# A change to a kernel

A Trainium2 kernel in raw Bass. Each change is traced through the code before it is run; then its result is given, and at the end why.

## The inputs

From the reference program:

~~~python
D_MODEL = 1024
BATCH = 1
SEQ = 512
DEPTH = 2
N_A = DEPTH // 2
N_B = DEPTH - N_A
N_HEADS = 16
HEAD_DIM = D_MODEL // N_HEADS
D_FF = 4 * D_MODEL
CONV_W = 3
Q_BLOCK = 128
N_MOD = 6
EPS = 1e-6
kernel_name = "yoco_shortconv_fox_adaln_trunk"
_drawn_inputs = setup_inputs
def setup_inputs(seed: int = 0) -> dict:
    key = jax.random.key(seed)
    ks = jax.random.split(key, 24)
    D, H, hd, FF = D_MODEL, N_HEADS, HEAD_DIM, D_FF
    nrm = lambda k, shape, s: jax.random.normal(k, shape, jnp.float32) * s
    gain = lambda k, shape: 1.0 + 0.05 * jax.random.normal(k, shape, jnp.float32)
    return {
        "x": nrm(ks[0], (BATCH, SEQ, D), 1.0),
        "c": nrm(ks[1], (BATCH, D), 1.0),
        "ada_w": nrm(ks[2], (DEPTH, D, N_MOD * D), 0.5 * D ** -0.5),
        "ada_b": nrm(ks[3], (DEPTH, N_MOD * D), 0.1),
        "norm_mix_g": gain(ks[4], (DEPTH, D)),
        "norm_mlp_g": gain(ks[5], (DEPTH, D)),
        "sc_w_in": nrm(ks[6], (N_A, D, 3 * D), D ** -0.5),
        "sc_conv": nrm(ks[7], (N_A, CONV_W, D), CONV_W ** -0.5),
        "sc_w_out": nrm(ks[8], (N_A, D, D), D ** -0.5),
        "kv_norm_g": gain(ks[9], (D,)),
        "w_kv": nrm(ks[10], (D, 2 * D), D ** -0.5),
        "k_norm_g": gain(ks[11], (hd,)),
        "w_f": nrm(ks[12], (D, H), 0.5 * D ** -0.5),
        "b_f": jax.random.uniform(ks[13], (H,), jnp.float32, 1.0, 6.0),
        "q_w": nrm(ks[14], (N_B, D, D), D ** -0.5),
        "q_norm_g": gain(ks[15], (N_B, hd)),
        "o_w": nrm(ks[16], (N_B, D, D), D ** -0.5),
        "mlp_w1": nrm(ks[17], (DEPTH, D, FF), D ** -0.5),
        "mlp_w2": nrm(ks[18], (DEPTH, FF, D), FF ** -0.5),
    }
def setup_inputs(seed=0):
    import zlib
    import numpy as np
    out = dict(_drawn_inputs(seed))
    spreads = {}
    factors = {'kv_norm_g': 8.0, 'k_norm_g': 8.0, 'w_f': 8.0, 'q_norm_g': 8.0}
    for name, (base, spread) in spreads.items():
        noise = np.random.default_rng([zlib.crc32(name.encode()), seed]).standard_normal(out[name].shape)
        drawn = base * np.exp(spread * noise) if base else spread * noise
        out[name] = __import__('jax').numpy.asarray(drawn.astype(out[name].dtype))
    for name, factor in factors.items():
        out[name] = (out[name] * factor).astype(out[name].dtype)
    return out
~~~

## The kernel

This version passes the check below. Parts that the changes do not touch are left out, as marked.

~~~python
from contextlib import ExitStack
import concourse.bass as bass
from concourse import mybir
F32 = mybir.dt.float32
F32R = mybir.dt.float32r
BF16 = mybir.dt.bfloat16
ALU = mybir.AluOpType
ACT = mybir.ActivationFunctionType
AX_X = mybir.AxisListType.X
P = 128
D = 1024
T = 512
KT = D // P
TT = T // P
FF = 4 * D
CH = FF // D
HEADS = 16
HD = D // HEADS
# ... lines 19 to 41 left out
G_SLOT = {"a11": 0, "s1": 1, "a12": 2, "a22": 3}
SUM_SLOT = {"s2": 0, "s3": 1, "s4": 2}
REGION_AFTER_LAST = [0, 1, 4, 5, 2, 3, 6, 7]
LAST_BANKS = [7, 0]
GROUP = 4
# ... lines 47 to 52 stand in the diff
KVQ_ORDER = [("k", 0), ("v", 0), ("k", 1), ("q", 0), ("q", 1), ("v", 1)]
KVQ_ORDER += [(kind, j) for j in range(2, KT) for kind in "kqv"]
BLOCK_OF = {name: KVQ + n for n, name in enumerate(KVQ_ORDER)}
NORM_ORDER = [(kind, j) for j in range(KT) for kind in "kq"]
NORM_OF = {name: n for n, name in enumerate(NORM_ORDER)}
# ... lines 58 to 75 left out
def yoco_trunk(nc, x_in, c_in, ada_w, ada_b, norm_mix_g, norm_mlp_g, sc_w_in, sc_conv, sc_w_out,
# ... lines 77 to 80 left out
    def size(shape, dt):
        n = 2 if dt == BF16 else 4
        for s in shape[1:]:
            n *= s
        return -(-n // 64) * 64
# ... lines 86 to 93 left out
    def stacked(offset, specs):
        made = []
        for name, shape, dt in specs:
            made.append(at(name, shape, dt, offset))
            offset += size(shape, dt)
        return made
# ... lines 100 to 102 left out
    h_hi, h_lo = stacked(region_h, [("h_hi", act3, F32R), ("h_lo", act3, F32R)])
    region_g = region(2 * size(act3, F32))
    g_hi, g_lo = stacked(region_g, [("g_hi", act3, F32R), ("g_lo", act3, F32R)])
    ada_first, = stacked(region_g, [("ada_first", [P, ADA_SLOTS, KT, 2, P], F32)])
# ... lines 107 to 118 left out
    x_rows, = stacked(region_kv, [("x_rows", [P, TT, D], F32)])
# ... lines 120 to 128 left out
    x_rms_last, = stacked(region_kv + 2 * size([P, 2, 2, T], F32) + 2 * size([P, PT_BLOCKS, P], F32),
                          [("x_rms_last", [P, T], F32)])
    region_w = region(2 * size([P, GROUP, KT, P], F32))
    region_vp = region(size([P, TT, 4, HD], F32))
# ... lines 133 to 138 left out
    region_qk = region(2 * size([P, 2, T], F32))
    ta, ty = stacked(region_qk, [("ta", [P, 2, T], F32), ("ty", [P, 2, T], F32)])
    qk, = stacked(region_qk, [("qk", [P, 2, 2, T], F32R)])
    region_tb = region(size([P, 2, T], F32))
    tb, = stacked(region_tb, [("tb", [P, 2, T], F32)])
    first_sq_hi, = stacked(region_tb, [("first_sq_hi", [P, T], F32R)])
    sq_lo, = stacked(region_tb + size([P, T], F32), [("sq_lo", [P, T], F32R)])
    region_tc = region(size([P, 2, T], F32))
    tc, = stacked(region_tc, [("tc", [P, 2, T], F32)])
    sq_hi, = stacked(region_tc + size([P, T], F32), [("sq_hi", [P, T], F32R)])
    region_tv = region(size([P, T], F32))
# ... lines 150 to 156 left out
    assert top[0] == region_tv + size([P, 2, T], F32)
    ident = new("ident", [P, P], F32)
    ones = new("ones", [P, P], F32)
    v_parts, = stacked(region_vp, [("v_parts", [P, TT, 4, HD], F32R)])
    spare_lo, = stacked(region_vp, [("spare_lo", [P, 1, KT, P], F32R)])
    spare_raw, = stacked(region_vp, [("spare_raw", [P, 1, KT, P], F32)])
# ... lines 163 to 168 stand in the diff
    cols = new("cols", [P, ROWS], F32)
    ada_bias = new("ada_bias", [P, 2 * NMOD * KT], F32)
    mod = new("mod", [P, 2 * NMOD * KT], F32)
    gains = new("gains", [P, 4, KT], F32)
    c_act = new("c_act", [P, KT], F32)
# ... lines 174 to 186 left out
    g_places = [(region_tb, region_kv + 2 * size(w2_shape, F32)), (region_vp, region_qk)]
# ... lines 188 to 194 left out
    gs_lo, = stacked(region_g + size([P, 2, 2, 2, T], F32) + size([P, 2, T], F32), [("gs_lo", sum_shape, F32R)])
# ... lines 196 to 214 left out
    with ExitStack() as ctx:
        banks = ctx.enter_context(nc.psum_tensor("bank", [P, 8, T], F32))
        bank = [banks[:, i, :] for i in range(8)]
        def sem(name):
            return ctx.enter_context(nc.semaphore(name))
# ... lines 220 to 223 left out
        ada_in = [[sem(f"ada_in{s}{half}") for half in range(2)] for s in range(ADA_SLOTS)]
# ... lines 225 to 231 left out
        raw_in = [sem(f"raw_in{s}") for s in range(GROUP)]
# ... lines 233 to 236 left out
        act_step = sem("act_step")
        vec_step = sem("vec_step")
        cols_pe = sem("cols_pe")
        cols_ok = sem("cols_ok")
# ... lines 241 to 246 stand in the diff
        ada_used = sem("ada_used")
        ada_folded = sem("ada_folded")
        acc_zero = sem("acc_zero")
        ada_turned = sem("ada_turned")
        ada_red = sem("ada_red")
        mod_ok = sem("mod_ok")
        ms_ok = sem("ms_ok")
# ... lines 254 to 256 left out
        x_ok = sem("x_ok")
# ... lines 258 to 269 left out
        hi_ok = sem("hi_ok")
        lo_ok = sem("lo_ok")
        pe_done = sem("pe_done")
        bank_free = sem("bank_free")
# ... lines 274 to 334 left out
        HALF = [slice(0, T // 2), slice(T // 2, T)]
        HALF_OUT = [slice(0, T), slice(T, 2 * T)]
        ALL = slice(0, T)
        SPLIT = 3
# ... lines 339 to 349 left out
        OWN = [slice(0, HD), slice(HD, P)]
        @block.sync
        def _(sp):
            def columns(w, c0=0):
                v = w.rearrange("(k p) n -> p k n", p=P)
                return lambda i: (v[:, :, c0 + i * P:c0 + (i + 1) * P] if isinstance(i, int)
                                  else v[:, :, bass.ds(i * P + c0, P)])
            def load_block(s, block):
                sp.dma_start(raw[:, s, :, :], block).then_inc(raw_in[s], 16)
            c_g = columns(sc_w_in[0], D)
            for t in range(TT):
                sp.dma_start(x_rows[:, t, :], x_in[0, t * P:(t + 1) * P, :]).then_inc(x_loaded[t], 16)
            ada_rows = ada_w[0].rearrange("(k p) n -> p k n", p=P)
            def ada_unit(e):
                if e >= ADA_SLOTS:
                    sp.wait_ge(ada_strip, (e - ADA_SLOTS + 1) * STRIPS)
                for half in range(2):
                    k = slice(half * STRIPS, (half + 1) * STRIPS)
                    for n in range(2):
                        c0 = n * D + e * P
                        sp.dma_start(ada_first[:, e % ADA_SLOTS, k, n, :], ada_rows[:, k, c0:c0 + P]
                                     ).then_inc(ada_in[e % ADA_SLOTS][half], 16)
            first_w = sc_w_in[0].rearrange("(k p) n -> p k n", p=P)
            for k in range(KT):
                ada_unit(k)
                sp.dma_start(first_raw[:, k, :], first_w[:, k, D:D + GROUP * P]).then_inc(
# ... lines 376 to 390 left out
            def ada_pair(s, layer, part, pair):
                rows = bass.ds(pair * 2, 2) if not isinstance(pair, int) else slice(2 * pair, 2 * pair + 2)
                at = bass.ds(part * D, D) if not isinstance(part, int) else slice(part * D, (part + 1) * D)
                sp.dma_start(ada_raw[:, s, :].rearrange("p (a c) -> p a c", a=2),
                             ada_w[layer].rearrange("(k p) n -> p k n", p=P)[:, rows, at]).then_inc(ada_more[s], 16)
            def blocks(first, n, source, ada=None):
                with sp.Fori(0, n // GROUP) as i:
                    for s in range(GROUP):
                        sp.wait_ge(pe_done, 4 * i + (first + s) - 3)
                        load_block(s, source(4 * i + s))
                        if ada and s % 2:
                            layer, part = ada
                            sp.wait_ge(ada_used, 4 * i + (first + s - 1) - 2 + 2 * KT)
                            ada_pair(s // 2, layer, part, 2 * i + s // 2)
            def one_group(first, n0, source, slot_free, ada=None):
                for s in range(GROUP):
                    sp.wait_ge(*slot_free(s))
                    load_block(s, source(n0 + s))
                    if ada and s % 2:
                        layer, part = ada
                        sp.wait_ge(ada_used, first + n0 + s - 1 - 2 + 2 * KT)
# ... lines 412 to 429 left out
            first_slots = lambda s: (lo_ok, WOUT + 6) if s == 1 else (pe_done, MLP0 + s - 3)
            def last_mlp():
                up = columns(mlp_w1[1])
                w2 = mlp_w2[1].rearrange("(k p) n -> p k n", p=P)
                def load_up(n):
                    if n < UPS:
                        sp.wait_ge(pe_done, (MLP1 if n >= GROUP else OUT + GROUP) + n - 3)
                        load_block((MLP1 + n) % GROUP, up(n))
# ... lines 438 to 447 left out
                sp.wait_ge(pe_done, OUT + 1)
# ... lines 449 to 454 left out
                for c in range(LAST):
                    n0 = GROUP * (c + 2)
                    load_up(n0)
                    load_down("b11", c + 1, "p1")
                    load_up(n0 + 1)
                    load_down("b21", c + 1, "p2")
                    load_up(n0 + 2)
# ... lines 462 to 479 stand in the diff
                sp.wait_ge(pe_done, WOUT + GROUP + s - 3)
                block = columns(sc_w_out[0])(GROUP + s)
                if s == 1:
                    sp.dma_start(spare_raw[:, 0, :, :], block).then_inc(raw_in[s], 16)
                else:
                    load_block(s, block)
                if s % 2:
                    sp.wait_ge(ada_used, WOUT + GROUP + s - 1 - 2 + 2 * KT)
                    ada_pair(s // 2, 0, 5, 2 + s // 2)
# ... lines 489 to 518 left out
            for (kind, j), b in BLOCK_OF.items():
# ... lines 520 to 530 left out
                sp.wait_ge(pe_done, b - 3)
# ... lines 532 to 538 left out
            for n in range(KT):
# ... lines 540 to 545 left out
                if n < GROUP:
                    sp.wait_ge(pe_done, OUT + n - 3)
                    load_block(n, o_block(n))
                    continue
                if n == GROUP:
                    rest_of_pair(KT - 1)
                    sp.wait_ge(pe_done, BLOCK_OF["q", KT - 1] + 1)
# ... lines 553 to 567 left out
        def _(pool):
# ... lines 569 to 605 left out
            for half in range(2):
                other, one = OWN[1 - half], OWN[1 - half].start
# ... lines 608 to 614 left out
            pool.wait_ge(lo_ok, BLOCK_OF["q", 1] + 1)
# ... lines 616 to 622 left out
        def _(pe):
            mm, turn = nc.tensor.matmul, nc.tensor.transpose
# ... lines 625 to 628 left out
            def part_of(b, s, out, hi, lo, tiles, ready=None, cols=ALL, weights=(w_hi, w_lo)):
                pe.wait_ge(lo_ok, b + 1)
                for k in tiles:
                    if ready:
                        ready(k)
                    last = products(out, weights[0][:, s, k, :], weights[1][:, s, k, :], hi, lo, k, cols)
                return last
            def dense(g, jj, hi, lo, ready=None, between=None):
                if not isinstance(g, int) or g > 0:
                    pe.wait_ge(bank_free, 4 * g + jj - 3)
# ... lines 639 to 645 left out
                last.then_inc(pe_done, 1)
# ... lines 647 to 650 left out
            def norm_sum(n, half):
# ... lines 652 to 657 left out
                mm(out, ones[:], tb[:, 1 - half, cols], start=False, stop=True).then_inc(norm_pe, 1)
            def last_blocks(b, hi, lo, n, weights=(w_hi, w_lo)):
# ... lines 660 to 663 left out
                blocks = [b - SPLIT + 1 + i for i in range(SPLIT)]
                for one in blocks:
                    pe.wait_ge(bank_free, one - 3)
                    part(one, bank[one % GROUP], range(KT), HALF[0]).then_inc(half_done, 1)
                for one in blocks:
# ... lines 669 to 675 left out
                    last.then_inc(pe_done, 1)
            def first_blocks(base, targets, n, third):
                def step(which, half, k):
# ... lines 679 to 684 left out
                    last = products(out, weights_hi(k), weights_lo(k), h_hi, h_lo, k, HALF[half])
                    if half and k == KT - 1:
                        last.then_inc(done, 1)
                for half in range(2):
# ... lines 689 to 698 left out
                    if half == 0:
                        b, out = third
                        pe.wait_ge(half_ok, SPLIT * (n - 1) + 2)
                        part_of(b, b % GROUP, out, h_hi, h_lo, range(KT), cols=HALF[0])
            def block_target(b, out):
                return out, lambda k: w_hi[:, b % GROUP, k, :], lambda k: w_lo[:, b % GROUP, k, :], pe_done, (lo_ok, b + 1)
            def ada_sums(n):
                first, last = FOLD_PARTS[n]
                cols_out = slice(0, KT * (last - first))
                pe.wait_ge(ada_folded, FOLDS[n])
                pe.wait_ge(ada_red, n)
                for i in range(STRIPS):
                    strip = mm(bank[FOLD_BANK[n]][32 * i:32 * i + 32, cols_out], fold_sum[:],
# ... lines 712 to 723 stand in the diff
            nb = 2 * NMOD * KT
            turn(bank[6][:, 0:nb], rows_b[:], ident[0:nb, 0:nb]).then_inc(cols_pe, 1)
            def inv_turn():
                pe.wait_ge(inv_ok, 1)
                for t in range(TT):
# ... lines 729 to 734 stand in the diff
                    pe.wait_ge(ada_in[e % ADA_SLOTS][half], 32 * (e // ADA_SLOTS + 1))
# ... lines 736 to 742 stand in the diff
            def unit_sum(e):
                pe.wait_ge(ada_taken, e + 1)
                for n in range(2):
                    c = n * KT + e
                    one = mm(bank[6][:, n:n + 1], ada_acc[:, c * P:(c + 1) * P], ones[:, 0:1], start=(n == 0),
                             stop=True, skip_group_check=True)
                one.then_inc(ada_turned, 1)
            def x_turn(j):
                if j == 4:
                    pe.wait_ge(cols_ok, 1)
                if j > 5:
                    pe.wait_ge(x_ok, j - 1)
                for t in range(TT):
                    if j == 0:
                        pe.wait_ge(x_loaded[t], 16)
                    v = turn(bank[X_BANK[j]][:, t * P:(t + 1) * P], x_rows[:, t, j * P:(j + 1) * P], ident[:])
# ... lines 759 to 764 left out
            def first_products(k, blocks=range(FIRST_BLOCKS)):
                pe.wait_ge(lo_ok if k % 2 else first_lo_ok, k // 2 + 1)
                pe.wait_ge(hh_ok, H_MIX0 + k + 1)
                for b in blocks:
                    if k == 0:
                        pe.wait_ge(x_ok, b + 1 if b < GROUP else KT)
                    high, low = first_weights(b, k)
                    to = bank[FIRST_BANK[b]]
                    mm(to, high, h_hi[:, k, :], start=(k == 0), stop=False)
                    mm(to, low, h_hi[:, k, :], start=False, stop=False)
                    pe.wait_ge(h_ok, H_MIX0 + k + 1)
                    last = mm(to, high, h_lo[:, k, :], start=False, stop=(k == KT - 1))
                    if k == KT - 1:
                        last.then_inc(pe_done, 1)
                if b == FIRST_BLOCKS - 1 and k % 2 and k < KT - 1:
                    last.then_inc(first_used, 1)
            pe.wait_ge(cols_ok, 2)
            for j in range(4):
                x_turn(j)
            pe.wait_ge(c_ok, 2)
            unit_strips(0, (0,))
# ... lines 786 to 797 stand in the diff
            first_products(0, range(1, 2))
            unit_sum(1)
# ... lines 800 to 814 stand in the diff
                dense(WOUT // GROUP, jj, g_hi, g_lo, (lambda k: pe.wait_ge(g_ok, G_CONV + k + 1)) if jj == 0 else None)
            ada_sums(ADA_MLP)
            for jj in range(GROUP - SPLIT):
                dense(WOUT // GROUP + 1, jj, g_hi, g_lo)
            pe.wait_ge(ada_red, ADA_GATE2)
            last_blocks(WOUT + KT - 1, g_hi, g_lo, 1)
            def open_mlp(first, h_base, n):
                pe.wait_ge(bank_free, first - 3)
                first_blocks(h_base, [block_target(first + i, bank[i]) for i in range(2)], n, (first + 2, bank[2]))
                part_of(first + 2, 2, bank[2], h_hi, h_lo, range(KT), cols=HALF[1]).then_inc(pe_done, 1)
            def mlp(first, h_base, g_base, n):
                def up(c):
                    layer(first // GROUP + 4 * c, 2, h_hi, h_lo, None)
# ... lines 828 to 831 left out
                pe.wait_ge(bank_free, first)
                ada_sums(ADA_GATE2)
                for jj in range(3, 2 * GROUP):
                    dense(g + jj // GROUP, jj % GROUP, h_hi, h_lo)
# ... lines 836 to 839 left out
                layer(first // GROUP + 4 * (CH - 1), 1, h_hi, h_lo, None)
                ada_sums(ADA_ALL)
                layer(first // GROUP + 4 * (CH - 1) + 1, 1, h_hi, h_lo, None)
# ... lines 843 to 845 left out
            def up_block(n):
                b = MLP1 + n
                pe.wait_ge(bank_free, MLP1 if n < GROUP + 2 else b - 1)
                part_of(b, b % GROUP, bank[6 + n % 2], h_hi, h_lo, range(KT)).then_inc(pe_done, 1)
# ... lines 850 to 868 left out
            def gate_turn():
                pe.wait_ge(mod_ok, M_MLP1)
                pe.wait_ge(bank_free, MLP1)
# ... lines 872 to 876 left out
            def last_mlp():
# ... lines 878 to 893 left out
                def x_of_region(r, b=None, tiles=range(TT)):
# ... lines 895 to 900 left out
                    else:
                        pe.wait_ge(bank_free, MLP1 + UPS)
# ... lines 903 to 963 left out
            def logits(h):
# ... lines 965 to 967 left out
                for qt in Q_TILES:
                    at_bank, c0 = LOGITS_AT[qt]
                    c0 += qt * P
                    mm(bank[at_bank][:, c0:c0 + P], ident_b[:], mask_b[:], start=(qt > 0), stop=False,
                       skip_group_check=True)
# ... lines 973 to 975 left out
                for qt in Q_TILES:
# ... lines 977 to 981 left out
                    mm(o, queries[:, 1, half, q_cols], keys[:, 1, half, 0:n], start=False, stop=True,
                       skip_group_check=True).then_inc(s_ok, 1)
# ... lines 984 to 993 left out
            def output(h):
# ... lines 995 to 1003 left out
                def add(kt, t, start=False, stop=False):
# ... lines 1005 to 1122 left out
        def _(act):
# ... lines 1124 to 1129 left out
            def split(g, jj, beside=0):
                g, jj = g + jj // GROUP, jj % GROUP
                act.wait_ge(raw_in[jj], 16 * g + (16 - 16 * beside))
                go(w_hi[:, jj, :, :], raw[:, jj, :, :], ACT.Copy).then_inc(hi_ok, 1)
            def split_spare():
                act.wait_ge(raw_in[1], 16 * (WOUT // GROUP + 1) + 16)
                go(spare_hi[:, 0, :, :], spare_raw[:, 0, :, :], ACT.Copy).then_inc(hi_ok, 1)
            def split_out(s):
                act.wait_ge(out_raw_in[s], 16)
                go(out_hi[:, s, :, :], out_raw[:, s, :, :], ACT.Copy).then_inc(hi_ok, 1)
# ... lines 1140 to 1151 left out
            def norm_root(n, half, cols):
                act.wait_ge(norm_pe, norm_no(n, half))
                sums = bank[4][:, 0:cols.stop - cols.start]
                link(go(ty[:, 0, cols], sums, ACT.Ln, bias=eps_col[:], scale=1.0 / D))
                go(ty[:, 0, cols], ty[:, 0, cols], ACT.Exp, scale=-0.5).then_inc(norm_y, 1)
                go(tc[:, 0, cols], sums, ACT.Identity, bias=eps_col[:], scale=1.0 / D).then_inc(norm_v, 1)
            def h_tile(m, j, hi, shift, cols=ALL):
                act.wait_ge(hs_ok, m + 1)
                if shift is None:
                    go(hi[:, j, cols], hs_slot(j, cols), ACT.Copy).then_inc(hh_ok, 1)
                else:
                    go(hi[:, j, cols], hs_slot(j, cols), ACT.Identity, bias=shift).then_inc(hh_ok, 1)
            def kv_tile(m, j, cols):
                act.wait_ge(hs_ok, m + 1)
                go(h_hi[:, j, cols], rms_tile(j, cols), ACT.Copy, scale=kv_gain(j)).then_inc(hh_ok, 1)
            def half_square(n, half, i, b):
# ... lines 1168 to 1170 left out
                else:
                    act.wait_ge(bank_free, b - SPLIT + 1 + i + 1)
# ... lines 1173 to 1176 left out
            def norm_in_halves(n, b, tile):
# ... lines 1178 to 1181 left out
                for m in range(2 * KT):
# ... lines 1183 to 1188 left out
                    if m == (KT - 1 if n == 1 else KT) and n != 3:
                        split((b + 3) // GROUP, (b + 3) % GROUP)
# ... lines 1191 to 1198 left out
            def token_square(t):
                act.wait_ge(x_loaded[t], 16)
                go(x_sq[:, t, :], x_rows[:, t, :], ACT.Square, accum_out=tok[:, 0, t:t + 1]).then_inc(ms_ok, 1)
            def x_tile(j):
                act.wait_ge(x_turned, j + 1)
                go(x[:, j, :], bank[X_BANK[j]][:], ACT.Copy).then_inc(x_ok, 1)
# ... lines 1205 to 1210 left out
            act.wait_ge(ms_ok, TT)
            link(go(tok[:, 1, :], tok[:, 0, :], ACT.Ln, bias=eps_col[:], scale=1.0 / D))
# ... lines 1213 to 1215 left out
            def split_first(k):
                act.wait_ge(raw_in[k // 2] if k % 2 else first_in[k // 2], 16)
                go(first_hi[:, k, :], first_raw[:, k, :], ACT.Copy).then_inc(hi_ok if k % 2 else first_hi_ok,
                                                                             2 if k == KT - 1 else 1)
                if k % 2 == 0:
                    act.wait_ge(*((spare_in[k // 2], 16) if k // 2 < KT // 2 - 1 else (raw_in[0], 32)))
                    go(spare_hi[:, 0, k:k + 2, :], spare_raw[:, 0, k:k + 2, :], ACT.Copy).then_inc(spare_hi_ok, 1)
            def first_tile(j):
# ... lines 1224 to 1242 stand in the diff
            def step_bg(g, jj, j):
                act.wait_ge(bank_free, 4 * g + jj - 1)
                z_t = z[:, bass.ds(j, 1), CONV - 1:] if not isinstance(j, int) else z[:, j:j + 1, CONV - 1:]
                go(ta[:, jj % 2, :].rearrange("p (a t) -> p a t", a=1), z_t, ACT.Copy,
                   scale=col(cols, j + (R_CONV + 2 * KT))).then_inc(conv0, 1)
                act.wait_ge(bank_free, 4 * g + jj + 1)
                go(tile3(g_hi, j), tb[:, jj % 2, :], ACT.Copy).then_inc(g_hi_ok, 1)
                split(g, jj + 3)
# ... lines 1251 to 1254 left out
            def step_proj(base, next_weights):
                def step(g, jj, j):
                    act.wait_ge(bank_free, 4 * g + jj + 1)
# ... lines 1258 to 1262 left out
            def into_stream(first, n):
                for j in range(KT - SPLIT):
                    if first == WOUT and j == 2:
                        after = lambda g, jj: split_spare()
                    elif first != OUT:
                        after = lambda g, jj: split(g, jj + 3)
# ... lines 1269 to 1272 left out
                if n == 3:
                    split((last + 1) // GROUP, (last + 1) % GROUP, 1)
# ... lines 1275 to 1280 left out
                if n == 2:
                    act.wait_ge(wf_loaded, 16)
                    act.wait_ge(wf_zero, 2)
                    go(wf_hi[:, :, 0:HEADS], wf_raw[:], ACT.Copy).then_inc(wf_hi_ok, 1)
# ... lines 1285 to 1287 left out
            def mlp(first, g_base):
                def step_up(c):
                    def step(g, jj, j):
                        act.wait_ge(pe_done, 4 * g + jj + 1)
                        act.wait_ge(bank_free, 4 * g + jj)
                        act.wait_ge(g_ok, KT * c + j + (g_base - 1))
                        go(ta[:, jj % 2, :], bank[jj][:], ACT.Relu).then_inc(bank_free, 1)
                        act.wait_ge(bank_free, 4 * g + jj + 1)
# ... lines 1296 to 1308 left out
            def last_mlp():
# ... lines 1310 to 1312 left out
                def squares(n):
                    b, c, high, k = MLP1 + n, n // GROUP, n // 2 % 2, n % 2
                    act.wait_ge(pe_done, b + 1)
                    act.wait_ge(bank_free, b)
# ... lines 1317 to 1320 left out
                    go(to, of[:].rearrange("p (a t) -> p a t", a=2), ACT.Relu).then_inc(bank_free, 1)
                    act.wait_ge(bank_free, b + 1)
                    go(to, to, ACT.Square).then_inc(squared, 1)
                def high_g(name, c):
# ... lines 1325 to 1333 left out
                    if name in SUM_SLOT:
                        if c:
                            act.wait_ge(product_done, 7 * (c - 1) + {"s2": 2, "s3": 5, "s4": 6}[name])
                        go(gs_hi[:, SUM_SLOT[name], :, :], gs_raw[:, SUM_SLOT[name], :, :],
                           ACT.Copy).then_inc(pair_hi_ok[PAIR_OF[name]], 1)
                    else:
                        go(ga_hi[c % 2][:, slots, :, :], ga_raw[c % 2][:, slots, :, :],
                           ACT.Copy).then_inc(pair_hi_ok[PAIR_OF[name]], 1)
                def high_w(name, c):
                    if c == LAST:
                        act.wait_ge(w2_summed, 4 * LAST + 1 + W2_GATED.index(name))
# ... lines 1345 to 1565 left out
        def _(dve):
            steps = [0]
            tt, stt, ts = nc.vector.tensor_tensor, nc.vector.scalar_tensor_tensor, nc.vector.tensor_scalar
# ... lines 1569 to 1572 left out
            def split(g, jj):
                g, jj = g + jj // GROUP, jj % GROUP
                dve.wait_ge(hi_ok, 4 * g + jj + 1)
                tt(w_lo[:, jj, :, :], raw[:, jj, :, :], w_hi[:, jj, :, :], ALU.subtract).then_inc(lo_ok, 1)
# ... lines 1577 to 1604 left out
            def scaled(m, j, gain, cols=ALL):
                if m >= 4:
                    dve.wait_ge(h_ok, m - 3)
                stt(out=hs_slot(j, cols), in0=x[:, j, cols], scalar=gain(j), in1=rms[:, cols], op0=ALU.mult,
                    op1=ALU.mult).then_inc(hs_ok, 1)
            def h_low(m, j, shift, hi, lo, cols=ALL):
                dve.wait_ge(hh_ok, m + 1)
                if shift is None:
                    tt(lo[:, j, cols], hs_slot(j, cols), hi[:, j, cols], ALU.subtract).then_inc(h_ok, 1)
                else:
                    stt(out=lo[:, j, cols], in0=hs_slot(j, cols), scalar=shift(j), in1=hi[:, j, cols],
                        op0=ALU.add, op1=ALU.subtract).then_inc(h_ok, 1)
            def times_rms(m, j, part):
                tt(rms_tile(j, part), x[:, j, part], rms[:, part], ALU.mult).then_inc(hs_ok, 1)
            def kv_low(m, j, part):
                dve.wait_ge(hh_ok, m + 1)
                stt(out=h_lo[:, j, part], in0=rms_tile(j, part), scalar=kv_gain(j), in1=h_hi[:, j, part],
                    op0=ALU.mult, op1=ALU.subtract).then_inc(h_ok, 1)
            def query_tile(j):
                dve.wait_ge(h_ok, H_Q + j - 3)
                dve.wait_ge(hs_ok, H_Q)
                ts(hs_slot(j, ALL), rms_tile(j, ALL), gains[:, 2, j:j + 1], mcol(1, 0, j), ALU.mult,
                   ALU.add).then_inc(hs_ok, 1)
            def query_low(j):
                h_low(H_Q + j, j, None, g_hi, g_lo)
            def half_tile(n, half, i, b, layer, part):
                cols, one, j = HALF[half], b - SPLIT + 1 + i, KT - SPLIT + i
                if half == 0:
                    dve.wait_ge(half_done, SPLIT * (n - 1) + i + 1)
                else:
                    dve.wait_ge(pe_done, one + 1)
                    dve.wait_ge(bank_free, one)
                stt(out=x[:, j, cols], in0=bank[4 * half + one % GROUP][:, cols], scalar=mcol(layer, part, j),
                    in1=x[:, j, cols], op0=ALU.mult, op1=ALU.add).then_inc(bank_free if half else half_ok, 1)
            def half_add(n, half, i):
# ... lines 1640 to 1643 left out
                tt(ssum[:, cols], ssum[:, cols], tb[:, (i + 1 + half) % 2, cols], ALU.add).then_inc(ss_ok, 1)
            def norm_in_halves(n, b, layer, part, scale, low):
# ... lines 1646 to 1653 left out
                for half in range(2):
# ... lines 1655 to 1667 left out
                    if half == 0:
                        if n == 2:
                            split((b + 2) // GROUP, (b + 2) % GROUP)
                        if n == 1:
                            split((b + 3) // GROUP, (b + 3) % GROUP)
                        norm_end(n, 1, HALF[1])
            def ada_fold(part, used):
                dve.wait_ge(ada_used, used)
                one = part if isinstance(part, int) else bass.ds(part, 1)
                acc = (ada_acc[:, part * D:(part + 1) * D] if isinstance(part, int)
                       else ada_acc[:, bass.ds(part * D, D)])
                to = (fold[:, part, :, :].rearrange("p k s -> p (k s)") if isinstance(part, int)
                      else fold[:, bass.ds(part, 1), :, :].rearrange("p a k s -> p (a k s)"))
                nc.vector.tensor_reduce(to, acc.rearrange("p (b c) -> p b c", c=32), AX_X, ALU.add,
                                        apply_transpose=True).then_inc(ada_folded, 1)
            def ada_finish(n, layer):
# ... lines 1684 to 1686 left out
                tt(mod[:, part], bank[FOLD_BANK[n]][:, 0:KT * (last - first)], ada_bias[:, part],
                   ALU.add).then_inc(ada_red, 1)
                dve.wait_ge(ada_red, n + 1)
            def gain(n, layer, part, row, count, tiles=(0, KT)):
                k = (layer * NMOD + part) * KT
                stt(out=gains[:, n, tiles[0]:tiles[1]], in0=mod[:, k + tiles[0]:k + tiles[1]], scalar=1.0,
                    in1=cols[:, row + tiles[0]:row + tiles[1]], op0=ALU.add, op1=ALU.mult).then_inc(mod_ok, 1)
                dve.wait_ge(mod_ok, count)
            def unit_acc(e):
                return ada_acc[:, 0:2 * D].rearrange("p (a e c) -> p a e c", a=2, e=UNITS)[:, :, e, :]
            def unit_take(e):
# ... lines 1698 to 1708 stand in the diff
                       ALU.subtract).then_inc(spare_lo_ok, 1)
            def unit_gain(e):
                both = lambda t: t[:, 0:2 * KT].rearrange("p (a b) -> p a b", a=2)[:, :, e:e + 1]
                dve.wait_ge(ada_turned, e + 1)
                tt(both(mod), bank[6][:, 0:2].rearrange("p (a b) -> p a b", a=2), both(ada_bias),
                   ALU.add).then_inc(ada_red, 1)
                dve.wait_ge(ada_red, e + 1)
                gain(0, 0, 1, R_MIX, e + 1, (e, e + 1))
            def first_tile(j):
                if j >= 4:
                    dve.wait_ge(h_ok, H_MIX0 + j - 3)
                dve.wait_ge(x_ok, j + 1)
                dve.wait_ge(inv_turned, 1)
                stt(out=hs_slot(j, ALL), in0=x[:, j, :], scalar=gains[:, 0, j:j + 1], in1=bank[4][:], op0=ALU.mult,
                    op1=ALU.mult).then_inc(hs_ok, 1)
            def first_low(j):
                h_low(H_MIX0 + j, j, lambda i: mcol(0, 0, i), h_hi, h_lo)
# ... lines 1726 to 1732 left out
            link(ts(c_tmp[:], c_tmp[:], 1.0, None, ALU.add))
            link(nc.vector.reciprocal(c_tmp[:], c_tmp[:]))
            tt(c_act[:], cols[:, R_C:R_C + KT], c_tmp[:], ALU.mult).then_inc(c_ok, 1)
            dve.wait_ge(wide_zero, 1)
            dve.wait_ge(c_ok, 1)
            nc.vector.tensor_copy(c_wide[:, :, 0:1], c_act[:].rearrange("p (k a) -> p k a", a=1)).then_inc(c_ok, 1)
            dve.wait_ge(norm_y, 1)
            total, y, half_y2, inv = (tok[:, n, :] for n in range(4))
            link(stt(out=half_y2, in0=y, scalar=-0.5, in1=y, op0=ALU.mult, op1=ALU.mult))
            ts(total, total, 1.0 / D, EPS, ALU.mult, ALU.add).then_inc(norm_v, 1)
            dve.wait_ge(norm_v, 1)
            link(tt(half_y2, half_y2, total, ALU.mult))
            stt(out=inv, in0=half_y2, scalar=1.5, in1=y, op0=ALU.add, op1=ALU.mult).then_inc(inv_ok, 1)
            for k in range(KT):
                unit_take(k)
                unit_gain(k)
# ... lines 1749 to 1755 stand in the diff
            link(ts(q_gain[:], cols[:, R_QN:R_QN + 1], -HD ** -0.5, None, ALU.mult))
            link(ts(k_gain[:], cols[:, R_KN:R_KN + 1], -1.0, None, ALU.mult))
            link(nc.vector.tensor_reduce(fold_sum[:], ident[:].rearrange("p (r c) -> p c r", c=32), AX_X, ALU.add))
            dve.wait_ge(x_turned, KT)
            link(nc.vector.memset(z[:, :, 0:CONV - 1], 0.0))
            nc.vector.memset(ssum[:], 0.0).then_inc(ada_used, 2 * KT)
            def ada_step(g, jj, k, part):
                s, half = jj // 2, jj % 2
                acc = (ada_acc[:, part * D:(part + 1) * D] if isinstance(part, int)
                       else ada_acc[:, bass.ds(part * D, D)])
                dve.wait_ge(ada_more[s], 16 * g + 16)
                dve.wait_ge(ada_used, 4 * g + jj + 2 * KT)
# ... lines 1768 to 1775 stand in the diff
                ada_step(g, jj, j, 3)
                dve.wait_ge(pe_done, 4 * g + jj + 1)
                dve.wait_ge(bank_free, 4 * g + jj)
                z_t = z[:, bass.ds(j, 1), CONV - 1:]
                tt(z_t, bank[jj][:].rearrange("p (a t) -> p a t", a=1), z_t, ALU.mult).then_inc(bank_free, 1)
                split(g, jj + 3)
            def step_bg(g, jj, j):
                s = jj % 2
                acc = ta[:, s, :].rearrange("p (a t) -> p a t", a=1)
                dve.wait_ge(conv0, j + 1)
                stt(out=acc, in0=z[:, bass.ds(j, 1), 1:T + 1], scalar=col(cols, j + (R_CONV + KT)), in1=acc,
                    op0=ALU.mult, op1=ALU.add).then_inc(conv1, 1)
                dve.wait_ge(conv1, j + 1)
                stt(out=acc, in0=z[:, bass.ds(j, 1), 0:T], scalar=col(cols, j + R_CONV), in1=acc,
                    op0=ALU.mult, op1=ALU.add).then_inc(conv2, 1)
                dve.wait_ge(pe_done, 4 * g + jj + 1)
                dve.wait_ge(conv2, j + 1)
                tt(tb[:, s, :], bank[jj][:], ta[:, s, :], ALU.mult).then_inc(bank_free, 1)
                ada_step(g, jj, j, 4)
                dve.wait_ge(g_hi_ok, j + 1)
                dve.wait_ge(bank_free, 4 * g + jj + 1)
                tt(tile3(g_lo, j), tb[:, s, :], tile3(g_hi, j), ALU.subtract).then_inc(g_ok, 1)
                split(g, jj + 3)
# ... lines 1799 to 1804 left out
            def step_proj(layer, part, base, next_weights, behind=0):
                def step(g, jj, j):
                    dve.wait_ge(pe_done, 4 * g + jj + 1)
                    dve.wait_ge(bank_free, 4 * g + jj)
                    of = bank[4] if isinstance(g, int) and 4 * g + jj == OUT + GROUP else bank[jj]
                    stt(out=tile3(x, j), in0=of[:], scalar=mcol(layer, part, j), in1=tile3(x, j),
                        op0=ALU.mult, op1=ALU.add).then_inc(bank_free, 1)
# ... lines 1812 to 1820 left out
            def into_stream(first, n, layer, part, before_second_group=None):
# ... lines 1822 to 1847 left out
                if n == 2:
                    dve.wait_ge(wf_hi_ok, 1)
                    tt(wf_lo[:, :, 0:HEADS], wf_raw[:], wf_hi[:, :, 0:HEADS], ALU.subtract).then_inc(wf_ok, 1)
# ... lines 1851 to 1858 left out
            def mlp(layer, first, g_base):
                def step_up(c, ada):
                    def step(g, jj, j):
                        s = jj % 2
                        dve.wait_ge(bank_free, 4 * g + jj + 1)
                        tt(tb[:, s, :], ta[:, s, :], ta[:, s, :], ALU.mult).then_inc(g_a, 1)
                        dve.wait_ge(g_a, KT * c + j + (g_base - KT + 1))
                        dve.wait_ge(g_hi_ok, KT * c + j + (g_base + 1))
                        tt(tile3(g_lo, j), tb[:, s, :], tile3(g_hi, j), ALU.subtract).then_inc(g_ok, 1)
# ... lines 1868 to 1875 left out
                def step_down(c, ada):
                    add = step_proj(layer, 5, None, None)
# ... lines 1878 to 1948 left out
            def normalize(h):
                for first in (0, 2):
# ... lines 1951 to 1953 left out
                    for i in range(first, first + 2):
# ... lines 1955 to 1957 left out
                        one = ts(p, p, p_inv[:, s:s + 1], None, ALU.mult)
# ... lines 1959 to 2068 left out
            def g_sum(name, c):
# ... lines 2070 to 2072 left out
                if name == "s1":
                    dve.wait_ge(squared, GROUP * c + GROUP)
                    dve.wait_ge(g_summed, 4 * c + G_SUM_AT["s3"])
                    one = tt(a21, a21, a22, ALU.add)
                elif name == "s2":
# ... lines 2078 to 2080 left out
                    one = tt(s2, a21, a11, ALU.subtract)
                elif name == "s3":
# ... lines 2083 to 2085 left out
                    one = tt(s3, a11, a21, ALU.subtract)
                else:
# ... lines 2088 to 2090 left out
                    one = tt(s4, a12, s2, ALU.subtract)
# ... lines 2092 to 2100 left out
            def low_g(name, c):
                wait_high(name, c)
                if name in SUM_SLOT:
                    s = SUM_SLOT[name]
                    one = tt(gs_lo[:, s, :, :], gs_raw[:, s, :, :], gs_hi[:, s, :, :], ALU.subtract)
                else:
                    slots = {"a11": slice(0, 2) if c == LAST else slice(0, 1), "s1": slice(1, 2), "a2": slice(2, 4)}[name]
                    one = tt(ga_lo[c % 2][:, slots, :, :], ga_raw[c % 2][:, slots, :, :], ga_hi[c % 2][:, slots, :, :],
                             ALU.subtract)
                one.then_inc(pair_ok[PAIR_OF[name]], 1)
            def w_sum(name, c):
# ... lines 2112 to 2114 left out
                if name == "t1":
                    dve.wait_ge(w2_in["t3"], 16 * (c + 1))
                    dve.wait_ge(w2_in["b11"], 16 * (c + 1))
                    one = tt(t1, b12, b11, ALU.subtract)
                elif name == "t2":
                    dve.wait_ge(w2_in["b22"], 16 * (c + 1))
                    dve.wait_ge(w2_summed, 4 * c + W2_SUM_AT["t1"])
                    one = tt(t2, b22, t1, ALU.subtract)
                elif name == "t3":
                    one = tt(b12, b22, b12, ALU.subtract)
                else:
                    dve.wait_ge(w2_in["b21"], 16 * (c + 1))
                    dve.wait_ge(w2_summed, 4 * c + W2_SUM_AT["t2"])
                    one = tt(t4, b21, t2, ALU.subtract)
# ... lines 2129 to 2133 left out
            def take(i, c):
# ... lines 2135 to 2139 left out
                if c == 0 and i not in (4, 5):
                    one = nc.vector.tensor_copy(to, of)
                else:
                    dve.wait_ge(taken, 7 * c + (-6, -1, -2, -3, 3, 2, 0)[i])
                    one = tt(to, of, to, ALU.add)
# ... lines 2145 to 2251 left out
~~~

## The check

Each version is built for the chip and then run in the instruction-level simulator with its race detector on. The run must end, and the outputs must be finite and agree with the reference within bounds. A version can fail by a data race, a semaphore race, a deadlock, NaN or inf, wrong values, a read of memory that it has not written, or a refusal by the build. The simulator fills memory that was never written with NaN and refuses most reads of bytes that still belong to an earlier tile.

## Change 1, to the kernel above

~~~diff
--- before.py
+++ after.py
@@ -47,6 +47,7 @@
 UNITS = KT
 FIRST_BLOCKS = GROUP + 1
 FIRST_BANK = [0, 1, 2, 3, 5]
+STEPPED = (5, 7)
 ADA_SLOTS = 4
 X_BANK = [0, 1, 2, 3, 7, 5, 7, 5]
 STRIPS = 4
@@ -163,6 +164,10 @@
     spare_hi, = stacked(region_kv + size([P, KT, T + CONV - 1], F32) + size([P, NMOD * D], F32) + size([P, 2, 2 * D], F32),
                         [("spare_hi", [P, 1, KT, P], F32R)])
     spare = (spare_hi, spare_lo)
+    region_ty = region_qk + size([P, 2, T], F32)
+    beside_hi, = stacked(region_tb, [("beside_hi", [P, 1, KT, P], F32R)])
+    beside_lo, = stacked(region_ty, [("beside_lo", [P, 1, KT, P], F32R)])
+    beside_raw, = stacked(region_ty, [("beside_raw", [P, 1, KT, P], F32)])
     region_rows = region(2 * size([P, P], F32))
     rows_a, rows_b = stacked(region_rows, [("rows_a", [ROWS, P], F32), ("rows_b", [2 * NMOD * KT, P], F32)])
     fold, fold_sum = stacked(region_rows, [("fold", [P, NMOD, KT, STRIPS], F32), ("fold_sum", [P, P // STRIPS], F32)])
@@ -241,6 +246,7 @@
         silu_e = sem("silu_e")
         c_ok = sem("c_ok")
         ada_strip = sem("ada_strip")
+        ada_stepped = sem("ada_stepped")
         ada_taken = sem("ada_taken")
         wide_zero = sem("wide_zero")
         first_used = sem("first_used")
@@ -462,18 +468,29 @@
                     load_down("t3", c + 1, "p7")
                     load_down("b22", c + 1, "p3")
                     load_up(n0 + 3)
-            for s in range(1, GROUP):
-                sp.wait_ge(*((first_used, s + 1) if s < GROUP - 1 else (pe_done, GROUP)))
-                load_block(s, c_g(GROUP + s))
-                if s == 1:
-                    sp.wait_ge(ms_ok, TT)
-                    ada_pair(0, 0, 2, 0)
-                if s == 2:
-                    ada_pair(1, 0, 2, 1)
+            sp.wait_ge(first_used, 2)
+            load_block(1, c_g(GROUP + 1))
+            sp.wait_ge(ms_ok, TT)
+            ada_pair(0, 0, 2, 0)
+            sp.wait_ge(first_used, 3)
+            load_block(2, c_g(GROUP + 2))
+            ada_pair(1, 0, 2, 1)
+            sp.wait_ge(hi_ok, KT // 2)
+            sp.dma_start(beside_raw[:, 0, :, :], c_g(GROUP + 3)).then_inc(raw_in[3], 16)
+            x_v = columns(sc_w_in[0], 2 * D)
+            sp.wait_ge(pe_done, FIRST_BLOCKS)
+            load_block(0, x_v(0))
             for s in range(2):
                 sp.wait_ge(ada_used, 2 * KT + 2 * s + 2)
                 ada_pair(s, 0, 2, 2 + s)
-            blocks(KT, KT, columns(sc_w_in[0], 2 * D), (0, 3))
+            for n in range(KT):
+                s = n % GROUP
+                if n:
+                    sp.wait_ge(pe_done, KT + n - 3)
+                    load_block(s, x_v(n))
+                if s % 2:
+                    sp.wait_ge(ada_used, 3 * KT + n - 3)
+                    ada_pair(s // 2, 0, 3, n // 2)
             blocks(2 * KT, KT, columns(sc_w_in[0], 0), (0, 4))
             blocks(WOUT, GROUP, columns(sc_w_out[0]), (0, 5))
             for s in range(GROUP):
@@ -712,12 +729,9 @@
                                fold[:, first:last, :, i], start=True, stop=True, skip_group_check=True)
                 strip.then_inc(ada_turned, 1)
             zeros = c_wide[:].rearrange("p k a -> p (k a)")
-            def keep_busy(n, wide=True):
-                for i in range(n):
-                    mm(bank[0][:] if wide else bank[0][:, 0:2 * P], ones[:] if wide else zeros[:, 0:P],
-                       x_rows[:, 0, 0:T] if wide else zeros, start=True, stop=True, skip_group_check=True)
             pe.wait_ge(wide_zero, 1)
-            keep_busy(10, False)
+            for _ in range(10):
+                mm(bank[0][:, 0:2 * P], zeros[:, 0:P], zeros, start=True, stop=True, skip_group_check=True)
             pe.wait_ge(consts, C_ONES)
             pe.wait_ge(rows_in, 16 * 3)
             turn(bank[7][:, 0:R_MLP], rows_a[0:R_MLP, :], ident[0:R_MLP, 0:R_MLP]).then_inc(cols_pe, 1)
@@ -729,6 +743,7 @@
                     v = turn(bank[4][:, t * P:(t + 1) * P], tok[:, 3, t:t + 1].broadcast_to([P, P]), ident[:])
                 v.then_inc(inv_turned, 1)
             def unit_strips(e, halves=(0, 1)):
+                halves = (1,) if e in STEPPED else halves
                 if e:
                     pe.wait_ge(ada_red, e)
                 for half in halves:
@@ -736,7 +751,7 @@
                     for i in range(STRIPS):
                         k = half * STRIPS + i
                         strip = mm(bank[6][32 * i:32 * i + 32, 0:2 * P], c_wide[:, k, :],
-                                   ada_first[:, e % ADA_SLOTS, k, :, :], start=(half == 0), stop=(half == 1),
+                                   ada_first[:, e % ADA_SLOTS, k, :, :], start=(half == 0 or e in STEPPED), stop=(half == 1),
                                    skip_group_check=True)
                         if half:
                             strip.then_inc(ada_strip, 1)
@@ -786,12 +801,10 @@
             x_turn(4)
             unit_strips(0, (1,))
             inv_turn()
+            unit_sum(0)
             x_turn(5)
-            unit_sum(0)
             x_turn(6)
             x_turn(7)
-            pe.wait_ge(x_ok, 1)
-            keep_busy(1)
             unit_strips(1, (0,))
             first_products(0, range(0, 1))
             unit_strips(1, (1,))
@@ -800,15 +813,18 @@
             first_products(0, range(2, FIRST_BLOCKS))
             for k in range(1, KT - 1):
                 unit_strips(k + 1)
-                first_products(k, range(0, 1))
+                opened = 3 if k + 1 in STEPPED or k + 2 in STEPPED else 1
+                first_products(k, range(0, opened))
                 unit_sum(k + 1)
-                first_products(k, range(1, FIRST_BLOCKS))
+                first_products(k, range(opened, FIRST_BLOCKS))
             first_products(KT - 1)
             pe.wait_ge(rows_more, 16 * 8)
             pe.wait_ge(x_ok, KT)
             turn(bank[7][:, 0:ROWS], rows_a[:], ident[0:ROWS, 0:ROWS]).then_inc(cols_pe, 1)
-            for jj in range(FIRST_BLOCKS - GROUP, GROUP):
+            for jj in range(FIRST_BLOCKS - GROUP, GROUP - 1):
                 dense(1, jj, h_hi, h_lo)
+            pe.wait_ge(bank_free, GROUP)
+            part_of(KT - 1, 0, bank[GROUP - 1], h_hi, h_lo, range(KT), weights=(beside_hi, beside_lo)).then_inc(pe_done, 1)
             layer(2, 3 * KT // GROUP - 2, h_hi, h_lo, None)
             ada_sums(ADA_GATE)
             for jj in range(GROUP):
@@ -1224,19 +1240,25 @@
                 h_tile(H_MIX0 + j, j, h_hi, mcol(0, 0, j))
             split_first(0)
             x_tile(5)
+            first_tile(0)
             x_tile(6)
-            first_tile(0)
             x_tile(7)
             for k in range(1, KT):
                 split_first(k)
                 first_tile(k)
             split(1, 1)
+            split(1, 2)
+            def split_beside():
+                act.wait_ge(raw_in[3], 32)
+                go(beside_hi[:, 0, :, :], beside_raw[:, 0, :, :], ACT.Copy).then_inc(hi_ok, 1)
             def step_cg(g, jj, j):
                 act.wait_ge(pe_done, 4 * g + jj + 1)
                 of = bank[FIRST_BANK[j] if j < FIRST_BLOCKS else jj]
                 go(z[:, bass.ds(j, 1), CONV - 1:] if not isinstance(j, int) else z[:, j:j + 1, CONV - 1:],
                    of.rearrange("p (a t) -> p a t", a=1), ACT.Copy).then_inc(bank_free, 1)
-                if j >= 3:
+                if j == 1:
+                    split_beside()
+                if j >= FIRST_BLOCKS:
                     split(g, jj + 3)
             def step_xv(g, jj, j):
                 split(g, jj + 3)
@@ -1698,11 +1720,27 @@
                 acc = unit_acc(e)
                 sums = bank[6][:, 0:2 * P].rearrange("p (a c) -> p a c", a=2)
                 dve.wait_ge(ada_strip, (e + 1) * STRIPS)
-                nc.vector.tensor_copy(acc, sums).then_inc(ada_taken, 1)
+                if e in STEPPED:
+                    dve.wait_ge(ada_stepped, STRIPS * (STEPPED.index(e) + 1))
+                    tt(acc, sums, acc, ALU.add).then_inc(ada_taken, 1)
+                else:
+                    nc.vector.tensor_copy(acc, sums).then_inc(ada_taken, 1)
+            def unit_steps(e, first):
+                acc = unit_acc(e)
+                dve.wait_ge(ada_in[e % ADA_SLOTS][0], 32 * (e // ADA_SLOTS + 1))
+                for k in range(first, first + 2):
+                    row = ada_first[:, e % ADA_SLOTS, k, :, :]
+                    if k == 0:
+                        one = ts(acc, row, c_act[:, 0:1], None, ALU.mult)
+                    else:
+                        dve.wait_ge(ada_stepped, STRIPS * STEPPED.index(e) + k)
+                        one = stt(out=acc, in0=row, scalar=c_act[:, k:k + 1], in1=acc, op0=ALU.mult, op1=ALU.add)
+                    one.then_inc(ada_stepped, 1)
             def split_first(k):
                 dve.wait_ge(hi_ok if k % 2 else first_hi_ok, k // 2 + 1)
                 tt(first_lo[:, k, :], first_raw[:, k, :], first_hi[:, k, :],
                    ALU.subtract).then_inc(lo_ok if k % 2 else first_lo_ok, 2 if k == KT - 1 else 1)
+            def split_first_spare(k):
                 if k % 2 == 0:
                     dve.wait_ge(spare_hi_ok, k // 2 + 1)
                     tt(spare_lo[:, 0, k:k + 2, :], spare_raw[:, 0, k:k + 2, :], spare_hi[:, 0, k:k + 2, :],
@@ -1749,7 +1787,13 @@
                 first_tile(k)
                 split_first(k)
                 first_low(k)
+                split_first_spare(k)
+                if k + 2 in STEPPED:
+                    unit_steps(k + 2, 0)
+                if k + 1 in STEPPED:
+                    unit_steps(k + 1, 2)
             split(1, 1)
+            split(1, 2)
             dve.wait_ge(cols_pe, 3)
             nc.vector.tensor_copy(cols[:, R_MLP:ROWS], bank[7][:, R_MLP:ROWS]).then_inc(cols_ok, 1)
             dve.wait_ge(cols_ok, 3)
@@ -1768,8 +1812,13 @@
                 stt(out=acc, in0=ada_raw[:, s, half * D:(half + 1) * D], scalar=col(c_act, k), in1=acc,
                     op0=ALU.mult, op1=ALU.add).then_inc(ada_used, 1)
             dve.wait_ge(acc_zero, 1)
+            def split_beside():
+                dve.wait_ge(hi_ok, KT)
+                tt(beside_lo[:, 0, :, :], beside_raw[:, 0, :, :], beside_hi[:, 0, :, :], ALU.subtract).then_inc(lo_ok, 1)
             def step_cg(g, jj, j):
-                if j >= 3:
+                if j == 1:
+                    split_beside()
+                if j >= FIRST_BLOCKS:
                     split(g, jj + 3)
                 ada_step(g, jj, j, 2)
             def step_xv(g, jj, j):
~~~

### Trace

**Step 1. The hunks in order.**
- Constants: `STEPPED = (5, 7)`.
- Buffers: `beside_hi` on `region_tb`, `beside_lo` and `beside_raw` on `region_ty` (second half of `region_qk`).
- Semaphore `ada_stepped`.
- SP: loads unrolled. Block 7 goes to `beside_raw`, and `x_v(0)` moves ahead of two `ada_pair`s.
- PE: `keep_busy` and one `x_ok` wait go. `unit_strips` skips half 0 for units 5 and 7 (bank 6). `unit_sum(0)` moves before `x_turn(5)`. `opened` is 1 or 3, and block 7 uses the beside weights.
- ACT: `first_tile(0)` precedes `x_tile(6)`; `split(1, 2)` is early; `split_beside` runs at j = 1; ordinary splits start at j = 5.
- DVE: `unit_steps`, an adding `unit_take`, a later spare split, `split(1, 2)` and `split_beside`.

**Step 2. Sizes and operands.** `[P, 1, KT, P]` is 1024 floats, 4096 bytes. `region_tb` holds `[P, 2, T]`, 4096 bytes, and `region_ty` is the second 4096 of `region_qk`. No allocation grows. `beside_lo` lies exactly on `beside_raw`, so the subtract is in place at equal addresses. `tt(acc, sums, acc, ALU.add)` has one PSUM input. The Trainium skill's PSUM page allows VectorE at most one, so this is legal. `unit_steps` has one SBUF tensor, or two at partition 0, with `c_act[:, k:k + 1]` an fp32 [P,1] scalar. `c_act` was finished before `dve.wait_ge(c_ok, 1)`.

**Step 3. Is the arithmetic of the stepped units right?** Strips k = 4..7 go to quadrants i = 0..3 of bank 6 with `start=True`, each clearing its own quadrant. Without that start, half 1 would add onto the previous unit; `or e in STEPPED` prevents it. DVE forms, per partition, the sum over k = 0..3 of row times `c_act`. The strips hold the already reduced sums for k = 4..7 in one row per quadrant. `unit_sum` multiplies by `ones[:, 0:1]`, summing every partition, so both parts add to the same dot product.

**Step 4. `ada_stepped` by hand.** At k = 3 `unit_steps(5, 0)` runs: step 0 has no wait, count 1; step 1 waits 1, count 2. At k = 4 `unit_steps(5, 2)` waits 2 then 3, count 4. `unit_take(5)` waits 4*(0+1) = 4. At k = 5 unit 7 goes to 5, waits 5, goes to 6. At k = 6 it waits 6, 7 and reaches 8. `unit_take(7)` waits 8. Each in-place read of `acc` follows a wait on its writer.

**Step 5. Are the rows of units 5 and 7 there, and not overwritten?** DVE waits `ada_in[1][0] >= 64` and `ada_in[3][0] >= 64`. Two DMAs of 16 per unit make 32, so 64 is the second unit. Unit 5 is issued after `ada_strip >= 8`, i.e. unit 1's strips on both halves. DVE reaches that wait after `unit_take(3)`, so SP's condition is already met and no cycle forms. Unit 7 needs `ada_strip` 16, met before k = 5. There are only 8 units, so slots 1 and 3 are not reloaded. `g_hi` takes the same region in `step_bg`, behind DVE's `bank_free` increments. `unit_take` still sees four strip increments per unit, since `if half` counts only half 1.

**Step 6. Does `opened = 3` wedge PE?** At k = 3, 4, 5, 6 PE runs blocks 0..2, then `unit_sum(k + 1)`, then blocks 3 and 4. Blocks 0..2 need `first_lo`, h_hi and h_lo of tile k, all ready by the end of DVE iteration k. `unit_take(k + 1)` follows in iteration k + 1 and needs of PE only strips already issued. Block 4, with the spare weights, stays in the last part. The spare split now follows `first_low(k)`, which waits for ACT's `first_tile(k)`; ACT makes the spare high half before that tile. No dependence runs backwards.

**Step 7. The reordered opening.** `unit_sum(0)` waits `ada_taken >= 1`, which needs the four strips that PE issued just before. ACT's `first_tile(0)` needs `unit_gain(0)`, `inv_turn` and x tile 0, all independent of `x_tile(6)`. PE's `x_turn(6)` needs `x_ok` 5 and `x_turn(7)` needs 6; `x_tile(5)` precedes `first_tile(0)`. So there is no loop. The dropped `pe.wait_ge(x_ok, 1)` guarded bank 0; `first_products(0, range(0, 1))` waits `x_ok, b + 1` = 1 itself.

**Step 8. Counts for blocks 5 to 8.** `hi_ok` after `split_first(7)` is 1+1+1+2 = 5. `split(1, 1)` makes 6, `split(1, 2)` 7, beside 8, and at j = 5 `split(1, 4)`, block 8, makes 9. DVE waits 6, 7, `KT` = 8, then 9. `lo_ok` follows: 6, 7, 8. PE's `part_of(KT - 1, ...)` waits `lo_ok >= 8`, and `bank_free >= 4` matches 4+3-3 for bank 3. The range to `GROUP - 1` gives dense blocks 5 and 6 only, so block 7 is counted once in `pe_done`.

**Step 9. Can `raw_in[3]` be met by the wrong load?** ACT waits 16 for the k = 7 rows. SP waits `hi_ok >= 4`; the value goes 3 to 5 only when `split_first(7)` completes. Then beside brings 32, and ACT waits 32. `x_v(3)` waits `pe_done >= 8`, which is block 7 done, then 48 meets `split(2, 3)`. `raw_in[0]` is 32 after the last spare rows, and `x_v(0)` makes 48 after `pe_done >= 5`.

**Step 10. Raw and weight slots.** `first_raw` k = 4, 5 share slot 2. `load_block(2)` waits `first_used >= 3`, PE finished with k = 5, so both splits of those rows are over. ACT's `split(1, 2)` into `w_hi` slot 2 is behind that load. Slot 3 keeps k = 6, 7 until `x_v(3)`, after block 7. Slots for n = 1, 2, 4 wait 6, 7, 9, the block that last held the slot.

**Step 11. SP's ada pairs.** The two tail pairs wait 18 and 20. Then n = 1, 3, 5, 7 wait 22, 24, 26, 28 and load pairs 0, 1, 2, 3. The old form gave 4i + s + 21: the same 22, 24, 26, 28. `x_v(0)` first waits `pe_done >= 5`, which no ada step feeds, so SP cannot stall DVE for ever.

**Step 12. Do the beside bytes hold anything live?** ACT writes `beside_hi` after `pe_done >= 2`, when all eight h tiles are finished. `tb` is written next in `step_bg` after `pe_done >= 17`, past PE's read in block 7. `ty` is next seen in `norm_root`, later still. The raw load is earlier, after `first_used` 3 and `hi_ok` 4, when h tiles 6 and 7 may be alive. The placement of `hs_slot` is left out, so an overlap with `ty` can neither be shown nor ruled out. DVE's overwrite of `beside_raw` is behind `hi_ok >= 8`, which is ACT's read.

**Step 13. Weighing.** The printed counts all agree and no cycle is found. The riskiest new access is the DMA into `beside_raw`. Its semaphore is ordered by `sp.wait_ge(hi_ok, KT // 2)`, and its PE reader by `lo_ok >= 8`. The remaining doubt is a hidden tenant of `ty` at that moment, which would be a data race. The forecast is a pass.

Verdict before the run: it passes the check (chance of passing: 80 in 100).

### Result

The version passed the check. It also gave the right result on a Trainium2 chip.

## Why change 1 passed

A near version failed with a semaphore race:

~~~text
SemaphoreRace: Activation (I-7195) waits for semaphore $131 raw_in3 >= 16, which can be met by SP (I-198) (incremented it to 16) and also by SP (I-209) (incremented it to 32): on hardware the wait may pass after either.
~~~

From that version to this one:

~~~diff
--- before.py
+++ after.py
@@ -471,5 +471,4 @@
             sp.wait_ge(first_used, 2)
             load_block(1, c_g(GROUP + 1))
-            sp.dma_start(beside_raw[:, 0, :, :], c_g(GROUP + 3)).then_inc(raw_in[3], 16)
             sp.wait_ge(ms_ok, TT)
             ada_pair(0, 0, 2, 0)
@@ -477,4 +476,6 @@
             load_block(2, c_g(GROUP + 2))
             ada_pair(1, 0, 2, 1)
+            sp.wait_ge(hi_ok, KT // 2)
+            sp.dma_start(beside_raw[:, 0, :, :], c_g(GROUP + 3)).then_inc(raw_in[3], 16)
             x_v = columns(sc_w_in[0], 2 * D)
             sp.wait_ge(pe_done, FIRST_BLOCKS)
~~~

The weak place is `raw_in[3]`, which counts two loads in turn: the last rows of `first_raw`, and the block sent to `beside_raw`. ACT's `split_first(7)` waits for 16 on it and then reads `first_raw`. `split_beside` waits for 32.

The beside load's increments must therefore be ordered after the wait for 16, or after the increments which that wait counts. `sp.wait_ge(hi_ok, KT // 2)`, a wait for 4, ensures that. The odd tiles raise `hi_ok` to 3, and `split_first(7)` adds 2, so 4 is first passed when that ACT copy has finished.

The near version issued the same DMA directly after `load_block(1, c_g(GROUP + 1))`, behind `first_used` 2 alone, which says nothing of tile 7. Its message names this: ACT's wait for `raw_in3 >= 16` can be met by SP's I-198 or by I-209. The wait is likely the one in `split_first(7)`.

The rule is in the message and in the Trainium skill's DMA page: two DMAs in flight on one semaphore can fill each other's count. On a chip the near version could let ACT read rows not yet landed (not run).

The other new counts agree, such as `ada_stepped` reaching 4 before `unit_take(5)` and 8 before `unit_take(7)`.

The trace in hindsight. Step 9 decided it: "the value goes 3 to 5 only when `split_first(7)` completes" recounts as 1+1+1 and then 2, and the wait is for 4. The waits 16, 32 and 48 on slot 3, the stepped counts 4 and 8, the `hi_ok` values 5 to 9 and the ada waits 22, 24, 26, 28 recount as stated.

One remark in step 3 is too wide. The previous unit's `unit_sum` opens with `start=(n == 0)`, which clears the written bits of bank 6, and then writes columns 0 and 1. Without the added start, half 1 would therefore add onto old values only in those two columns and overwrite the rest.

Step 12 rested on left-out lines, the placement of `hs_slot`. The simulator reported no race over `ty`, so that doubt is closed for the checker; the chip's right result agrees but does not prove the order. Step 10's slot sharing and step 6's spare weights for block 4 also used names whose definitions are not printed.

To carry over. When a load is added to a semaphore that an earlier load already counts on, check that its issue waits for something that only follows the consumer's wait on the earlier count, or the increments which that wait counts, and recount that value by hand.
